# Two transformer layers with convolution, neighbourhood attention, differential attention and feed-forward

A Trainium2 kernel in Tile, and a series of changes to it. Each change is traced through the code, then its result is given.

The kernel runs `L = 2` layers over 512 tokens, with most activations held as channel blocks on the 128 partitions. `weights` loads a weight block by DMA, ScalarE and VectorE split it into high and low halves, and `mm3` multiplies the halves on TensorE in three products that accumulate in PSUM, whose banks are tagged "mm", "sc", "tr" or "av". TensorE keeps code order under `manual_schedule`; `chunk` calls `tick` at every fourth chunk, and `tick` starts queued attention units, which continue in stages marked by their `yield` values. The other engines are ordered by the dependencies between tile accesses, and `bufs` and `pbufs` set how many tiles of a tag can be live. The feed-forward part works through 22 blocks in three `PARTS`, with a block product scheme in `seven`, and adds the down projection to the residual `x`.

## The inputs

The reference program's inputs, by name, type and shape:

~~~text
x: float32 [1, 512, 1024]
p: float32 [2, 1, 512, 256]
norm_mix: float32 [2, 1024]
w_in: float32 [2, 1024, 7168]
lam_q1: float32 [2, 64]
lam_k1: float32 [2, 64]
lam_q2: float32 [2, 64]
lam_k2: float32 [2, 64]
subln_g: float32 [2, 128]
conv_w: float32 [2, 31, 1, 512]
conv_b: float32 [2, 512]
cln_g: float32 [2, 512]
cln_b: float32 [2, 512]
rpb: float32 [2, 8, 15, 31]
w_br_a: float32 [2, 512, 1024]
w_br_b: float32 [2, 512, 1024]
w_br_c: float32 [2, 512, 1024]
w_o: float32 [2, 1024, 1024]
norm_ffn: float32 [2, 1024]
w_ffn_gate: float32 [2, 1024, 2816]
w_ffn_up: float32 [2, 1024, 2816]
w_ffn_down: float32 [2, 2816, 1024]
norm_ple: float32 [2, 1024]
w_ple_in: float32 [2, 256, 1024]
w_ple_gate: float32 [2, 1024, 1024]
norm_final: float32 [1024]
~~~

## The kernel

This version passes the check below. Parts that the changes do not touch are left out, as marked.

~~~python
import math
import numpy as np
import concourse.bass as bass
import concourse.bacc as bacc
import concourse.tile as tile
from concourse import mybir
from concourse.bass_utils import run_bass_kernel_spmd
from concourse.masks import make_identity
F32 = mybir.dt.float32
F32R = mybir.dt.float32r
I32 = mybir.dt.int32
AF = mybir.ActivationFunctionType
ALU = mybir.AluOpType
AX = mybir.AxisListType
PSUM = bass.MemoryType.PSUM
DRAM = bass.MemoryType.DRAM
P = 128
L = 2
S = 512
GW = 64
GR = 8
D = 1024
KD = 8
HA = 4
HC = 8
CB = 512
CON3W = 31
HALO = CON3W // 2
NA_KR = 8
NA_KC = 16
NW = 448
KEYS = ((0, 192), (64, 256), (192, 256), (320, 192))
PLE = 256
DFF = 2816
NFB = DFF // P
PARTS = (range(0, 8), range(8, 15), range(15, 22))
EPS = 1e-6
OFF_QA, OFF_KA, OFF_VA, OFF_GLU = 0, 512, 1024, 1536
OFF_QC, OFF_KC, OFF_VC, OFF_G = 2560, 3072, 3584, 4096
FILL = -1.0e30
PAR_L = 8 + 8 + 8 + 1 + 4 + 4 + 4 + 4 * CON3W
PAR = L * PAR_L + 8
WARM = 8
BG = dict(glu=2, natten=1, values=3, diff=1, gatec=2, branchc=2, gateb=4, mergea=4, mergea2=2)
FIRST = (["v"] * 4 + ["pt"] * 2 + ["y", "b"], ["y"] * 5 + ["pt"] * 2 + ["b"])
EARLY = 6
QUARTERS = (2, 4, 6)
ORDER = (0, 2, 4, 6, 1, 3, 5, 7)
GAP = 144
HIGH = 200
WAIT = 3
SOON = 20
VALW = 2
BACC = dict(dynamic_dma_scratch_size=1024)
def lam_init(i):
    return 0.8 - 0.6 * math.exp(-0.3 * i)
class Net:
# ... lines 58 to 71 left out
    def run(self, gen):
        e = [self.now, gen, self.phase]
        self.live.append(e)
        self.step(e)
        return e
# ... lines 77 to 84 left out
    def tick(self):
# ... lines 86 to 89 left out
        if self.queue and max(self.free, self.queue[0][0]) <= self.now:
# ... lines 91 to 94 left out
            self.phase = old
    def later(self, gen, delay, gap):
        self.queue.append((self.now + delay, gen, self.phase, gap))
    def drain(self, e):
        while e in self.live:
            self.step(e)
    def chunk(self):
        self.chunks += 1
        if self.chunks % 4 == 0:
            self.tick()
    def ready(self, fn):
        if self.rb is not None:
            fn()
        else:
            self.wait.append((self.phase, fn))
    def nm(self, s):
        self.uid += 1
        return f"{self.phase}_{s}_{self.uid}"
    def sb(self, tag, shape, dt=F32, bufs=None):
        return self.pool.tile(shape, dt, name=self.nm(tag), tag=tag, bufs=bufs or self.bufs[tag])
    def parts_of(self, tag, shape, n, dt=F32):
        t = self.sb(tag, [P, n, *shape], dt)
        return [t[:, k] for k in range(n)]
    def ps(self, tag, shape=(P, 512), dt=F32):
        return self.psum.tile(list(shape), dt, name=self.nm(tag), tag=tag, bufs=self.pbufs[tag])
    def act(self, out, in_, func, table=None, **kw):
        i = self.nc.scalar.activation(out, in_, func, **kw)
        if table is not None:
            if table != self.act_set:
                self.act_prev, self.act_now, self.act_set = self.act_now, [], table
            for q in self.act_prev:
                self.tc.add_manual_dep(
                    i.ins, q,
                    mybir.DependencyInfo(mybir.DependencyClass.NoSync, mybir.DependencyReason.DATA),
                    reason="table",
                )
            self.act_now.append(i.ins.name)
        return i
    def tt(self, out, a, b, op):
        return self.nc.vector.tensor_tensor(out, a, b, op)
    def stt(self, out, a, s, b, op0, op1):
        return self.nc.vector.scalar_tensor_tensor(out, a, s, b, op0, op1)
    def split(self, hi, lo, src):
        self.act(hi, src, AF.Copy)
        return self.tt(lo, src, hi.bitcast(F32), ALU.subtract)
    def weights(self, ap, n):
        with self.tc.high_priority(offset=min(self.w_ahead, self.tc.cur_priority - self.p0)):
            raw = self.sb("wr", [P, 1024])
            hi = self.sb("wh", [P, 1024], F32R)
            lo = self.sb("wl", [P, 1024], F32R)
            self.nc.sync.dma_start(raw[:, :n], ap[:, :n])
            self.low = self.split(hi[:, :n], lo[:, :n], raw[:, :n])
        return hi, lo
    def mm3(self, out, wh, wl, ah, al, first, last):
        mm = self.nc.tensor.matmul
        mm(out, wh, ah, start=first, stop=False)
        mm(out, wh, al, start=False, stop=False)
        mm(out, wl, ah, start=False, stop=last)
    def gemm(self, out, ap, acts, first=True, last=True):
        n = len(acts)
        for o in range(0, n, 8):
            c = min(8, n - o)
            wh, wl = self.weights(ap[:, o * P:(o + c) * P], c * P)
            for k in range(c):
                s = slice(k * P, (k + 1) * P)
                h = self.halves(acts[o + k])
                self.mm3(out, wh[:, s], wl[:, s], h[0], h[1],
                         first and o + k == 0, last and o + k == n - 1)
                self.chunk()
    def pair(self, outs, aps, acts):
        n = len(acts)
        ws = [self.weights(ap, n * P) for ap in aps]
        for ks in (range(n - 1), (n - 1,)):
            for out, (wh, wl) in zip(outs, ws):
                for k in ks:
                    s = slice(k * P, (k + 1) * P)
                    self.mm3(out, wh[:, s], wl[:, s], *self.halves(acts[k]), k == 0, k == n - 1)
                    self.chunk()
    def norm(self, sq, n, waits, done, spread=True, eps=None):
        nc = self.nc
        yield waits[0]
        st = self.ps("tr", (P, 4, P))
        for c in range(4):
            nc.tensor.transpose(st[:, c, :], sq[:, c * P:(c + 1) * P], self.ident)
        with self.tc.high_priority(offset=min(200, self.tc.cur_priority - self.p0) if n == D and self.p0 is not None else 0):
            sm = self.sb("sm", [P, 4])
            nc.vector.tensor_reduce(out=sm, in_=st, op=ALU.add, axis=AX.X)
            ms = self.sb("sm", [P, 4])
            if eps is None:
                nc.vector.tensor_scalar(ms, sm, 1.0 / n, EPS, ALU.mult, ALU.add)
            else:
                self.stt(ms, sm, 1.0 / n, eps, ALU.mult, ALU.add)
            col = self.sb("rc", [P, 4])
            nc.gpsimd.tensor_tensor(col, ms, self.power, ALU.pow)
        yield waits[1]
        bc = self.ps("tr", (P, 4, P))
        for c in range(4):
            nc.tensor.transpose(bc[:, c, :], col[:, c:c + 1].to_broadcast([P, P]), self.ident)
        bc = bc.rearrange("p a b -> p (a b)")
        done(col, self.spread(bc) if spread else bc)
    def rows(self, col, rb):
        self.col, self.rb = col, rb
        wait, self.wait = self.wait, []
        for ph, fn in wait:
            old, self.phase = self.phase, ph
            fn()
# ... lines 201 to 204 left out
    def scaled(self, xs):
        for k, x in enumerate(xs):
            yield 1
            self.tt(x, x, self.rb, ALU.mult)
            self.hs.append(self.operand(x, self.par(self.i, "mix", k), "h"))
    def main_norm(self, sq, waits=(2, 2), x=None):
        self.col = self.rb = None
        self.xin, self.hs = x, []
        self.run(self.norm(sq, D, waits, self.rows))
    def spread(self, bc):
        r = self.sb("rb", [P, 512])
        self.act(r, bc, AF.Copy)
        return r
    def operand(self, x, g, h):
# ... lines 219 to 225 left out
        return h
    def halves(self, h):
        return h if isinstance(h, tuple) else (h[:, 0, :], h[:, 1, :])
    def norm_chunk(self, k, x, g, tag, st):
        if k == KD - 1:
            self.sumsq(k, x, st)
        h = self.operand(x, g, tag)
        if k < KD - 1:
            self.sumsq(k, x, st)
        return h
# ... lines 236 to 243 left out
    def build(self):
        nc, tc, a = self.nc, self.tc, self.a
        self.bufs = dict(wr=3, wh=3, wl=3, h=8, qk=2, kh=2, v=4, pt=2, y=5, z=5, x=4, t=7, rp=4,
                         e=4, a=3, r=2, rb=1, ss=1, sm=8, rc=4, b=2, s=8)
        self.bg, self.w_ahead = BG, 400
        self.pbufs = dict(mm=3, sc=2, tr=2, av=1)
        with tc.tile_pool(name="sb", bufs=1) as self.pool, \
                tc.tile_pool(name="ps", bufs=1, space=PSUM) as self.psum, \
                tc.tile_pool(name="dr", bufs=1, space=DRAM) as dram:
            xs = dram.tile([KD, P, 512], F32, name="xs")
            self.pis = dram.tile([KD, P, 512], F32, name="pis")
            with tc.manual_schedule(engines={mybir.EngineType.PE}):
                h = self.opening()
                xsrc = a["xT"]
                for i in range(L):
                    h = self.layer(i, h, xsrc, xs)
                    xsrc = xs
    def opening(self):
        nc, a = self.nc, self.a
        self.p0 = None
        self.parts = self.sb("par", [P, PAR], bufs=1)
        self.small()
        xc = [t for _ in range(KD // 2) for t in self.parts_of("x", [512], 2)]
        raws = [self.sb(tag, [P, 512]) for tag in ("rp", "e") for _ in range(4)]
        head = self.sb("a", [P, KD + P])
        nc.sync.dma_start(head, a["head"])
        nc.scalar.dma_start(xc[0], a["xT"][0])
        nc.sync.dma_start(raws[0], a["w_0"][0])
        self.consts()
        warm = self.ps("av")
        for _ in range(WARM):
            nc.tensor.matmul(warm, self.zero_r, self.zero_r[:, None, :].to_broadcast([P, 4, P]),
                             start=True, stop=True)
        his = [t[:, o:o + 512] for t in [self.sb("y", [P, 1024], F32R) for _ in range(4)]
               for o in (0, 512)]
        los = [t[:, o:o + 512] for _ in range(2) for t in self.parts_of("qk", [1024], 2, F32R)
               for o in (0, 512)]
        self.first = [self.ps(tag) for tag in ("mm", "mm", "mm", "sc")]
        h, st = [], []
        self.i, self.phase = 0, "glu"
        for k in range(KD):
            if k:
                nc.sync.dma_start(xc[k], a["xT"][k])
                nc.sync.dma_start(raws[k], a["w_0"][k])
            if k == 3:
                nc.sync.dma_start(self.parts, a["par"])
            hi, lo = his[k], los[k]
            if k == 0:
                first = head[:, KD:]
                nc.vector.tensor_copy(hi[:, :P], first)
                self.tt(lo[:, :P], first, hi[:, :P].bitcast(F32), ALU.subtract)
            h.append(self.operand(xc[k], head[:, k:k + 1], FIRST[0][k]))
            c = slice(0 if k else P, 512)
            self.split(hi[:, c], lo[:, c], raws[k][:, c])
            ah, al = self.halves(h[k])
            if k == 0:
                self.opening_products(hi, lo, ah, al)
            for m, ps in enumerate(self.first if k else ()):
                s = slice(m * P, m * P + P)
                self.mm3(ps, hi[:, s], lo[:, s], ah, al, False, k == KD - 1)
            if k:
                self.sumsq(k - 1, xc[k - 1], st)
            if k == KD - 1:
                self.sumsq(k, xc[k], st)
                self.main_norm(st[0], (1, 1), xc)
            self.tick()
        self.p0 = self.tc.cur_priority
        return h
    def opening_products(self, hi, lo, ah, al):
        mm = self.nc.tensor.matmul
        cols = [slice(m * P, m * P + P) for m in range(len(self.first))]
# ... lines 315 to 322 left out
    def small(self):
# ... lines 324 to 331 left out
        self.sb("gap", [P, GAP], bufs=1)
    def par(self, i, name, k=0):
        off = {"mix": 0, "ffn": 8, "ple": 16, "sub": 24, "cb": 25, "lg": 29, "lb": 33, "cw": 37}
        c = L * PAR_L + k if name == "fin" else i * PAR_L + off[name] + k
        return self.parts[:, c:c + 1]
# ... lines 337 to 349 left out
    def lambdas(self):
        nc, a = self.nc, self.a
        lv = self.sb("t", [P, 2, 2 * L * 64])
        nc.sync.dma_start(lv, a["lam"])
        pr = self.sb("t", [P, 2 * L, 64])
        self.tt(pr, lv[:, 0, :].rearrange("p (a b) -> p a b", b=64),
                lv[:, 1, :].rearrange("p (a b) -> p a b", b=64), ALU.mult)
        ls = self.sb("lam", [P, 2 * L], bufs=1)
        nc.vector.tensor_reduce(out=ls, in_=pr, op=ALU.add, axis=AX.X)
        self.act(ls, ls, AF.Exp, table="exp")
        self.nlam = self.sb("nlam", [P, L], bufs=1)
        self.tt(self.nlam, ls[:, 0:L], ls[:, L:2 * L], ALU.subtract)
        self.subg = self.sb("subg", [P, L], bufs=1)
        for i in range(L):
            v = self.nlam[:, i:i + 1]
            nc.vector.tensor_scalar(v, v, lam_init(i), -1.0, ALU.add, ALU.mult)
            nc.vector.tensor_scalar(self.subg[:, i:i + 1], self.par(i, "sub"),
                                    1.0 - lam_init(i), None, ALU.mult)
    def layer(self, i, h, xsrc, xs):
        self.i, self.h = i, h
        zs, cs = [], []
        self.todo = self.taps(zs, cs)
        self.glu(zs)
        if i == 0:
            self.lambdas()
        yc, ya, yb = [], [], []
        sn, sd = {}, {}
        self.natten_in(0, sn, yc)
        self.drain(self.renorm)
        self.h = self.hs
        self.natten_v(sn)
        last = self.glu_last(zs)
        self.natten_in(1, sn, yc)
        next(last)
        self.natten_in(2, sn, yc)
        next(last)
        self.natten_in(3, sn, yc)
        acc, gb = [], []
        self.diff_in(0, sd, ya)
        self.diff_v(0, sd)
        self.diff_in(1, sd, ya)
        self.gate_c(acc, 0)
        self.diff_v(1, sd)
        self.diff_in(2, sd, ya)
        self.diff_in(3, sd, ya)
        for m in range(1, KD):
            self.gate_c(acc, m)
        for m in range(2):
            self.gate_b(gb, m, AF.Copy, None)
        for g in acc + gb:
            self.act(g, g, AF.Sigmoid, table="sigmoid")
        self.branch_c(acc, yc)
        for m in range(2, 4):
            self.gate_b(gb, m, AF.Sigmoid, "sigmoid")
        self.merge_a(ya, acc)
        conv = self.run(self.conv(cs, yb))
        pairs = self.inputs()
        for m in range(4, KD):
            self.gate_b(gb, m, AF.Sigmoid, "sigmoid")
            for n in ((0, 1), (2,), (3,), ())[m - 4]:
                self.input_block(pairs, n)
        self.drain(conv)
        mg = self.merge_b(yb, acc, gb)
        ws = self.pair_weights(4)
        x, h = self.w_o(mg, xsrc)
        self.input_pair(ws, pairs, 4)
        h = self.ffn(h, x)
        return self.ple(h, x, xs, self.inputs())
    def proj(self, col0, tag="mm"):
        if self.first:
            return self.first.pop(0)
        ps = self.ps(tag)
        self.gemm(ps, self.a["w_in"][self.i, col0 // P], self.h)
        return ps
    def glu(self, zs):
        self.phase = "glu"
        if not self.first:
            self.first = [self.ps("mm") for _ in range(2)]
            self.pair(self.first, [self.a["w_in"][self.i, (OFF_GLU + o) // P] for o in (CB, 0)], self.h)
        nc = self.nc
        for j in range(3):
            sg, ta = self.sb("t", [P, 512]), self.sb("t", [P, 512])
            z = self.sb("z", [P, GW + 2 * HALO, GR])
            zs.append(z)
            pg = self.proj(OFF_GLU + CB + j * P, "sc" if self.i == 0 and j == 2 else "mm")
            def gate(pg=pg, sg=sg):
                self.tt(sg, pg, self.rb, ALU.mult)
                self.act(sg, sg, AF.Sigmoid, table="sigmoid")
            self.ready(gate)
            pa = self.proj(OFF_GLU + j * P)
            def value(j=j, pa=pa, sg=sg, ta=ta, z=z):
                self.tt(ta, pa, self.rb, ALU.mult)
                zc = self.gated(z, ta, sg)
                if j:
                    self.background(zc, self.bg["glu"])
            self.ready(value)
    def gated(self, z, a, g):
# ... lines 447 to 452 left out
        return zc
    def glu_last(self, zs):
        self.phase = "glu"
        sg = self.sb("t", [P, 512])
        z = self.sb("z", [P, GW + 2 * HALO, GR])
        self.act(sg, self.proj(OFF_GLU + CB + 3 * P), AF.Sigmoid, table="sigmoid")
        yield
        self.phase = "glu"
        self.gated(z, self.proj(OFF_GLU + 3 * P), sg)
        zs.append(z)
        yield
    def taps(self, zs, cs):
        for j, z in enumerate(zs):
            zf = z.rearrange("p a b -> p (a b)")
            c = self.sb("z", [P, 512])
            cs.append(c)
            for d in range(CON3W):
                w = self.par(self.i, "cw", j * CON3W + d)
                src = zf[:, d * GR:d * GR + 512]
                if d == 0:
                    yield self.nc.vector.tensor_scalar(c, src, w, self.par(self.i, "cb", j),
                                                       ALU.mult, ALU.add)
                else:
                    yield self.stt(c, src, w, c, ALU.mult, ALU.add)
    def background(self, after, n):
        ph, self.phase = self.phase, "conv"
        for _ in range(n):
            i = next(self.todo, None)
            if i is not None:
                self.tc.add_manual_dep(
                    i.ins, after.ins.name,
                    mybir.DependencyInfo(mybir.DependencyClass.NoSync, mybir.DependencyReason.DATA),
                    reason="background")
        self.phase = ph
    def conv(self, cs, ys):
        self.phase = "conv"
        nc, i = self.nc, self.i
# ... lines 490 to 505 left out
        def done(col, rb):
            for j, c in enumerate(cs):
                self.tt(c, c, rb, ALU.mult)
                sg = self.sb("t", [P, 512])
                self.act(sg, c, AF.Sigmoid, table="sigmoid",
                         scale=self.par(i, "lg", j), bias=self.par(i, "lb", j))
                self.nc.vector.tensor_scalar(c, c, self.par(i, "lg", j), self.par(i, "lb", j),
                                             ALU.mult, ALU.add)
                if j % 2 == 0:
                    two = self.parts_of("qk", [2, 512], 2, F32R)
                y = two[j % 2]
                self.tt(c, c, sg, ALU.mult)
                self.split(y[:, 0, :], y[:, 1, :], c)
                ys.append(y)
        yield from self.norm(st[0], CB, (3, 1), done)
    def values(self, ap, half):
        mm = self.nc.tensor.matmul
        accs = [self.ps("mm") for _ in range(2)]
        for o in range(0, KD, 2):
            wh, wl = self.weights(ap[:, o * 512:(o + 2) * 512], 1024)
            for k in (o, o + 1):
                s = slice((k - o) * 512, (k - o + 1) * 512)
                for t, out in enumerate(accs):
                    hi, lo = (a[:, (2 * half + t) * P:(2 * half + t + 1) * P] for a in self.halves(self.h[k]))
                    mm(out, hi, wh[:, s], start=k == 0, stop=False)
                    mm(out, hi, wl[:, s], start=False, stop=False)
                    mm(out, lo, wh[:, s], start=False, stop=k == KD - 1)
                    self.chunk()
        vs = []
        for acc in accs:
            v = self.sb("v", [P, 2, 512], F32R)
            self.split(v[:, 0], v[:, 1], acc)
            vs.append(v)
        return vs
    def natten_in(self, pr, st, ys):
        self.phase = "natten"
        st4 = self.sb("qk", [P, 4, 512], F32R)
        k2 = self.sb("x", [P, 2, 512], F32R)
        for s, off in enumerate((OFF_QC, OFF_KC)):
            ps = self.proj(off + pr * P)
            f = 1.0 if s else 0.125
            nat, low = self.sb("kh", [P, 512], F32R), self.sb("t", [P, 512], F32R)
            if pr == 0:
                t = low.bitcast(F32)
                self.stt(t, ps, f, self.rb, ALU.mult, ALU.mult)
                ps, f = t, 1.0
            self.act(nat, ps, AF.Copy, scale=f)
            self.background(self.stt(low, ps, f, nat.bitcast(F32), ALU.mult, ALU.subtract),
                            self.bg["natten"])
            self.stack(nat, low, st4[:, 2 * s:2 * s + 2], k2 if s else None)
        ys.append(self.sb("y", [P, 2, 512], F32R))
        for u in range(2):
            self.later(self.natten_unit(pr, u, st4, k2, st, ys[pr]), 6 if pr == 3 else 5 if pr else 11, 2)
    def stack(self, nat, low, one, two):
        for n, part in enumerate((nat, low)):
            for st, r in ((one, 64 * n), (two, 64 - 64 * n)):
                for u in range(2):
                    if st is not None:
                        self.nc.sync.dma_start(st[r:r + 64, u].bitcast(F32),
                                               part[64 * u:64 * u + 64].bitcast(F32))
    def natten_v(self, st):
# ... lines 567 to 594 left out
        st["v"] = [w.rearrange("p a b c -> p (a b c)") for w in (*vs, *ends)]
    def natten_unit(self, pr, u, st4, k2, st, y):
        nc, i = self.nc, self.i
        mm = nc.tensor.matmul
# ... lines 599 to 654 left out
        av = self.ps(("av", "mm")[u])
        def values(c, v, p, first=False, last=False):
            mm(av[:, c], v, p, start=first, stop=last, skip_group_check=True)
        for k in range(2):
# ... lines 659 to 667 left out
        self.tt(y[rs, 1], y[rs, 1].bitcast(F32), av[ro], ALU.add)
    def gate_c(self, acc, m):
        self.phase = "gatec"
        ps = self.proj(OFF_G + 2 * D + m * P)
        if m % 2 == 0:
            acc += self.parts_of("x", [512], 2)
        self.background(self.act(acc[m], ps, AF.Copy), self.bg["gatec"])
    def branch_c(self, acc, ys):
        self.phase = "branchc"
        for m in range(KD):
            ps = self.ps("mm")
            self.gemm(ps, self.a["w_br_c"][self.i, m], ys)
            self.background(self.tt(acc[m], acc[m], ps, ALU.mult), self.bg["branchc"])
    def merge_a(self, ys, acc):
        self.phase = "mergea"
        for m in range(KD):
            ps = self.proj(OFF_G + m * P)
            g = self.sb("t", [P, 512])
            self.background(self.act(g, ps, AF.Sigmoid, table="sigmoid"), self.bg["mergea"])
            pb = self.ps("mm")
            self.gemm(pb, self.a["w_br_a"][self.i, m], ys)
            self.tt(g, g, pb, ALU.mult)
            self.background(self.tt(acc[m], acc[m], g, ALU.add), self.bg["mergea2"])
    def gate_b(self, gs, m, func, table):
        self.phase = "gateb"
        ps = self.proj(OFF_G + D + m * P)
        if m == 0:
            gs += [self.sb("kh", [P, 512]) for _ in range(2)]
        elif m % 2 == 0:
            gs += self.parts_of("v", [512], 2)
        self.background(self.act(gs[m], ps, func, table=table), self.bg["gateb"])
    def merge_b(self, ys, acc, gs):
        self.phase = "mergeb"
        out = []
        for m in range(KD):
            pb = self.ps("mm")
            self.gemm(pb, self.a["w_br_b"][self.i, m], ys)
            self.tt(gs[m], gs[m], pb, ALU.mult)
            self.tt(acc[m], acc[m], gs[m], ALU.add)
            mg = self.sb("y" if m < 5 else "v", [P, 2, 512], F32R)
            self.split(mg[:, 0, :], mg[:, 1, :], acc[m])
            out.append(mg)
        return out
    def scores(self, out, st4, k2, u, qs, ks):
        for n, st in enumerate((st4[:, 2 + u], k2[:, u])):
            self.nc.tensor.matmul(out, st4[:, u, qs], st[:, ks], start=n == 0, stop=n == 1)
    def diff_in(self, head, st, ys):
        self.phase = "diff"
        if head == 0:
            st["tabs"] = []
            for t in range(2):
                c = self.sb("r", [P, 512])
                self.nc.sync.dma_start(c, self.a["rope"][t])
                st["tabs"].append(c)
        st4 = self.sb("qk", [P, 4, 512], F32R)
        k2 = self.sb("x", [P, 2, 512], F32R)
        for s, off in enumerate((OFF_QA, OFF_KA)):
            ps = self.proj(off + head * P)
            raw, rot = self.sb("rp", [P, 512]), self.sb("rp", [P, 512])
            self.act(raw, ps, AF.Copy, scale=1.0 if s else 0.125)
            for b in range(4):
                o = b ^ 1
                self.nc.sync.dma_start(rot[32 * b:32 * b + 32], raw[32 * o:32 * o + 32])
            self.background(self.tt(raw, raw, st["tabs"][0], ALU.mult), self.bg["diff"])
            self.tt(rot, rot, st["tabs"][1], ALU.mult)
            self.tt(raw, raw, rot, ALU.add)
            nat, low = self.sb("kh", [P, 512], F32R), raw.bitcast(F32R)
            self.split(nat, low, raw)
            self.stack(nat, low, st4[:, 2 * s:2 * s + 2], k2 if s else None)
        box = dict(s0=self.sb("sm", [P, 4]))
        for qt in range(4):
            self.later(self.diff_unit(head, qt, st4, k2, st, box, ys), 6 if head else 9, 2)
    def diff_v(self, g, st):
        self.phase = "diff"
        st["v", g] = self.values(self.a["w_va"][self.i], g)
    def diff_unit(self, head, qt, st4, k2, st, box, ys):
        nc, i = self.nc, self.i
        half, t = qt // 2, qt % 2
        box[qt] = self.probs(st4, k2, qt, box["s0"])
        if t == 0:
            return
        yield 3
        ats = [box[2 * half], box[2 * half + 1]]
        pps = []
        for kp in range(2):
            pt = self.ps("tr", (P, 2, 256))
            for u in range(2):
                for t in range(2):
                    kc = 2 * kp + u
                    nc.tensor.transpose(pt[:, u, t * P:(t + 1) * P],
                                        ats[t][:, kc * P:(kc + 1) * P], self.ident)
            pp = self.sb("pt", [P, 2, 2, 256], F32R)
            self.split(pp[:, 0], pp[:, 1], pt)
            pps.append(pp)
        yield 2
        if half == 0:
            box["av"] = self.ps("av")
        av = box["av"]
        cs = slice(head * P, head * P + P)
        for kp in range(2):
            for u in range(2):
                v = st["v", kp][u]
                self.mm3(av[:, half * 256:half * 256 + 256], v[:, 0, cs], v[:, 1, cs],
                         pps[kp][:, 0, u], pps[kp][:, 1, u], kp * 2 + u == 0, kp * 2 + u == 3)
        if half == 0:
            return
        eps = self.sb("sm", [P, 4])
        self.stt(eps, box["s0"], EPS, box["s0"], ALU.mult, ALU.mult)
        o = self.sb("t", [P, 512])
        sq = self.sb("ss", [P, 512])
        self.act(sq, av, AF.Square)
        self.act(o, av, AF.Copy, scale=self.subg[:, i:i + 1])
        def done(col, bc):
            self.tt(o, o, bc, ALU.mult)
            y = self.sb("y", [P, 2, 512], F32R)
            self.split(y[:, 0, :], y[:, 1, :], o)
            ys.append(y)
        yield from self.norm(sq, P, (1, 2), done, spread=False, eps=eps)
    def probs(self, st4, k2, qt, s0):
        nc, i = self.nc, self.i
        qs = slice(qt * P, (qt + 1) * P)
        m = self.sb("s", [P, 10])
        es = []
        for u in range(2):
            sc = self.ps("sc")
            self.scores(sc, st4, k2, u, qs, slice(0, 512))
            nc.vector.tensor_reduce(out=m[:, u:u + 1], in_=sc, op=ALU.max, axis=AX.X, negate=True)
            e = self.sb("e" if u else "a", [P, 512])
            self.act(e, sc, AF.Exp, table="exp", bias=m[:, u:u + 1],
                     accum_out=m[:, 3:4] if u else s0[:, qt:qt + 1])
            es.append(e)
        nc.vector.reciprocal(m[:, 4:5], m[:, 3:4])
        self.stt(m[:, 5:6], m[:, 4:5], self.nlam[:, i:i + 1], s0[:, qt:qt + 1],
                 ALU.mult, ALU.mult)
        self.stt(es[0], es[1], m[:, 5:6], es[0], ALU.mult, ALU.add)
        return es[0]
    def w_o(self, mg, xsrc):
# ... lines 805 to 807 left out
        for m in range(KD):
            if m % 2 == 0:
                two = self.parts_of("x", [512], 2)
            xo = two[m % 2]
            self.nc.sync.dma_start(xo, xsrc[m])
            if m == 0:
                both = [self.ps("mm") for _ in range(2)]
                self.pair(both, self.a["w_o"][self.i, 0:2], mg)
            if m < 2:
                ps = both[m]
            else:
                ps = self.ps("mm")
                self.gemm(ps, self.a["w_o"][self.i, m], mg)
            self.tt(xo, xo, ps, ALU.add)
            h.append(self.norm_chunk(m, xo, self.par(self.i, "ffn", m), "h", st))
            xs.append(xo)
            if m == 4:
                self.mark = self.low_x
            if m in QUARTERS:
                self.four.append(self.quarters(xs, h, QUARTERS.index(m)))
        self.four.append(self.quarters(xs, h, 3))
# ... lines 829 to 858 left out
    def seven(self, wg, wu, bs, tags, spare, md, first, fb):
        nc = self.nc
        with self.tc.high_priority(offset=min(self.w_ahead, self.tc.cur_priority - self.p0)):
# ... lines 862 to 872 left out
            ws = {}
            def halve(hi, lo, src, names):
                i = self.split(hi, lo, src)
                for q, name in enumerate(names):
                    c = slice(q * 512, q * 512 + 512)
                    ws[name] = (hi[:, c], lo[:, c])
                return i
            wide = lambda: (self.sb("wh", [P, 1024], F32R), self.sb("wl", [P, 1024], F32R))
            i = halve(*wide(), g, ("a11", "a12"))
            if fb == 1:
                self.behind(i, self.held)
            low = halve(self.sb("kh", [P, 512], F32R), self.sb("a", [P, 512], F32R), a22, ("a22",))
            halve(*wide(), sums[0], ("s1", "s2"))
            i = self.tt(s3, s1, a22, ALU.add)
            self.behind(i, low)
            if first or fb < 3:
                self.behind(i, self.held if fb else self.mark)
            self.tt(s4, s3, g[:, up], ALU.add)
            halve(*spare, sums[1], ("s3", "s4"))
        A, C, Q = (self.ps(t, (P, 2, 256)) for t in tags)
        def product(out, w, b, first):
            wh, wl = ws[w]
            mm = nc.tensor.matmul
            for k in range(4):
                c = slice(k * P, k * P + P)
                bh, bl = bs[k][b]
                mm(out, wh[:, c], bh, start=first and k == 0, stop=False, skip_group_check=True)
                mm(out, wh[:, c], bl, start=False, stop=False, skip_group_check=True)
                mm(out, wl[:, c], bh, start=False, stop=k == 3, skip_group_check=True)
            self.chunk2()
        o = self.sb("t", [P, 2, 256])
        p1, p4 = o[:, 0], o[:, 1]
        p5 = self.sb("a", [P, 256])
        gg, uu = self.sb("t", [P, 2, 256]), self.sb("t", [P, 2, 256])
        head = fb == 0
        product(A[:, 0], "a11", "b11", True)
        self.act(p1, A[:, 0], AF.Copy)
        if head:
            product(Q[:, 1], "a12", "b21", True)
            product(C[:, 0], "s4", "b22", True)
        product(Q[:, 0], "a22", "t4", True)
        self.act(p4, Q[:, 0], AF.Copy)
        five = C[:, int(head)]
        product(five, "s2", "t1", True)
        self.flush(self.act(p5, five, AF.Copy))
        if not head:
            product(A[:, 0], "a12", "b21", False)
        product(Q[:, 0], "s1", "t3", False)
        product(A[:, 1], "s3", "t2", True)
        if head:
            self.tt(gg[:, 0], Q[:, 1], p1, ALU.add)
            self.tt(gg[:, 1], C[:, 0], p5, ALU.add)
        else:
            product(C[:, 0], "s4", "b22", False)
        rb = self.rb.rearrange("p (a b) -> p a b", a=2)
        self.tt(p5, p4, p5, ALU.subtract)
        self.tt(gg[:, 0], gg[:, 0] if head else A[:, 0], rb[:, 0], ALU.mult)
        self.tt(p1, A[:, 1], p1, ALU.subtract)
        self.tt(uu[:, 0], p1, Q[:, 0], ALU.subtract)
        self.tt(uu[:, 1], uu[:, 0], p5, ALU.add)
        self.tt(gg[:, 1], gg[:, 1] if head else C[:, 0], p1, ALU.subtract)
        self.tt(gg[:, 1], gg[:, 1], rb[:, 1], ALU.mult)
        def rest(then):
            i = self.act(gg, gg, AF.Silu, table="silu")
            if then is not None:
                self.behind(i, then)
            self.tt(gg, gg, uu, ALU.mult)
            self.held = self.split(*self.halves(md), gg.rearrange("p a b -> p (a b)"))
        self.pending.append(rest)
    def behind(self, i, then):
        self.tc.add_manual_dep(
            i.ins, then.ins.name,
            mybir.DependencyInfo(mybir.DependencyClass.NoSync, mybir.DependencyReason.DATA),
            reason="order",
        )
    def flush(self, then=None):
        while self.pending:
            self.pending.pop(0)(then)
    def chunk2(self):
        self.halfs += 1
        if self.halfs % 2 == 0:
            self.tick()
    def ffn(self, h, x):
# ... lines 956 to 963 left out
        for part in PARTS:
            mids = []
            for f, fb in enumerate(part):
                tags = (("mm", "mm", "mm"), ("sc", "sc", "av"))[fb % 2]
                md = md8[f]
                mids.append(md)
                wg, wu = self.a["w_fg"][i, fb], self.a["w_fu"][i, fb]
                self.seven(wg, wu, bs, tags, spare[fb % 2], md, part[0] and f < 2, fb)
            self.flush()
            down = [self.a["w_fd"][i, m][:, part[0] * P:(part[-1] + 1) * P] for m in range(KD)]
            two = [self.ps(("mm", "sc")[fb % 2 == 0]) for _ in range(2)]
            self.pair(two, down[:2], mids)
            for m in range(KD):
                if m < 2:
                    ps = two[m]
                else:
                    ps = self.ps("mm")
                    self.gemm(ps, down[m], mids)
                d = self.sb("t", [P, 512])
                self.tt(d, ps, self.rb, ALU.mult)
                self.tt(x[m], x[m], d, ALU.add)
                if part is PARTS[-1]:
                    if m in (0, 2):
                        qk = self.parts_of("qk", [2, 512], 2, F32R)
                    hn.append(self.norm_chunk(m, x[m], self.par(i, "ple", m),
                                              qk[m % 2] if m < 4 else "z", st))
        self.main_norm(st[0])
        return hn
    def inputs(self):
        self.phase = "pin"
        pairs = []
        for k in range(2):
            r = self.sb("t", [P, 512])
            self.nc.sync.dma_start(r, self.a["pT"][self.i, k])
            hi, lo = self.sb("e", [P, 512], F32R), self.sb("e", [P, 512], F32R)
            self.split(hi, lo, r)
            pairs.append((hi, lo))
        return pairs
    def input_block(self, pairs, m):
        self.phase = "pin"
        ps = self.ps("sc")
        self.gemm(ps, self.a["w_pi"][self.i, m], pairs)
        o = self.sb("t", [P, 512])
        self.act(o, ps, AF.Copy)
        self.nc.sync.dma_start(self.pis[m], o)
# ... lines 1009 to 1031 left out
    def embedded(self, m):
        t = self.sb("a", [P, 512])
        self.nc.sync.dma_start(t, self.pis[m])
        return t
    def ple(self, h, x, xs, pairs):
        self.phase = "ple"
        nc, i = self.nc, self.i
# ... lines 1039 to 1053 left out
            def gate(pg=pg, g=g):
                self.tt(g, pg, self.rb, ALU.mult)
                self.act(g, g, AF.Sigmoid, table="sigmoid")
# ... lines 1057 to 1078 left out
    def gains(self):
# ... lines 1080 to 1084 left out
        self.act(self.gain, o.rearrange("p a b -> p (a b)"), AF.Copy)
    def final(self, h, x, pairs, hn, most):
        nc, i, mm = self.nc, self.i, self.nc.tensor.matmul
        def side_by_side(src, k0, n):
            raw = self.sb("wr", [P, n, 2, P])
            hi, lo = self.sb("wh", [P, n, 2 * P], F32R), self.sb("wl", [P, n, 2 * P], F32R)
# ... lines 1091 to 1099 left out
        rows = [self.sb("y", [P, D]) for _ in range(4)]
        def products(out, ws, acts, t, ks):
            ts = slice(t * P, (t + 1) * P)
            for k in ks:
# ... lines 1104 to 1107 left out
                mm(out, lo[:, ts], ws[k][0], start=False, stop=z)
        def turn(tag, src, t):
            o = self.ps(tag, (P, 4, P))
            for u, a in enumerate(src):
                nc.tensor.transpose(o[:, u], a[:, t * P:(t + 1) * P], self.ident)
            return o.rearrange("p a b -> p (a b)")
# ... lines 1114 to 1145 left out
        def inputs(t):
            pis.append(self.ps("sc", (P, 256)))
            products(pis[t], wi, pairs, t, range(2))
        def chunks(t):
            pair.append(turn("tr", (hn[4], hn[5], x[0], x[1]), t))
# ... lines 1151 to 1188 left out
def _halves(w):
    b = _blocks(w).reshape(L, NFB, P, KD, P)
    return np.ascontiguousarray(b[:, :, :, ORDER]).reshape(L, NFB, P, D)
def _blocks(w):
    k, m = w.shape[-2:]
    lead = w.shape[:-2]
    n = len(lead)
    w = w.reshape(*lead, k // P, P, m // P, P)
    w = w.transpose(*range(n), n + 2, n + 1, n, n + 3)
    return np.ascontiguousarray(w).reshape(*lead, m // P, P, (k // P) * P)
def _wide(w):
    w = w.reshape(L, KD, P, 512).transpose(0, 2, 1, 3)
    return np.ascontiguousarray(w).reshape(L, P, KD * 512)
def _cols(v):
    v = v.reshape(-1, v.shape[-1])
    return v.reshape(v.shape[0], -1, P).transpose(2, 0, 1).reshape(P, -1)
def _token_order():
    t = np.arange(S)
    return (t % GR) * GW + t // GR
def _rope_tables():
    inv = np.float32(1.0) / (10000.0 ** (np.arange(0, 64, 2) / 64)).astype(np.float32)
# ... lines 1210 to 1231 left out
def _first(w):
    c = [OFF_GLU + (0 if m % 2 else CB) + m // 2 * P for m in range(4)]
    w = np.concatenate([w[:, o:o + P] for o in c], axis=1)
    return np.ascontiguousarray(w).reshape(KD, P, 4 * P)
def _layout(v):
# ... lines 1237 to 1248 left out
    return {
        "xT": np.ascontiguousarray(f["x"][0][n].T).reshape(KD, P, S),
        "pT": np.ascontiguousarray(f["p"][:, 0][:, n].transpose(0, 2, 1)).reshape(L, 2, P, S),
        "par": np.ascontiguousarray(np.concatenate(par, axis=1)),
        "lam": np.ascontiguousarray(np.broadcast_to(lam.reshape(1, 2, 2 * L * 64), (P, 2, 2 * L * 64))),
        "rope": _rope_tables(),
        "bias": _bias_tiles(f["rpb"]),
        "head": np.ascontiguousarray(np.concatenate([_cols(f["norm_mix"][0]), w_0[0, :, :P]], axis=1)),
        "w_0": w_0,
        "w_in": _blocks(w_in),
        "w_va": _wide(w_in[:, :, OFF_VA:OFF_VA + 512]),
        "w_vc": _wide(w_in[:, :, OFF_VC:OFF_VC + 512]),
        "w_br_a": _blocks(f["w_br_a"]),
        "w_br_b": _blocks(f["w_br_b"]),
        "w_br_c": _blocks(f["w_br_c"]),
        "w_o": _blocks(f["w_o"]),
        "w_fg": _halves(f["w_ffn_gate"]),
# ... lines 1266 to 1270 left out
def kernel(**inputs):
    arrays = _layout(inputs)
    nc = bacc.Bacc("TRN2", target_bir_lowering=False, num_devices=1, **BACC)
    a = {n: nc.dram_tensor(n, x.shape, mybir.dt.from_np(x.dtype), kind="ExternalInput").ap()
         for n, x in arrays.items()}
    a["out"] = nc.dram_tensor("out", (S, D), F32, kind="ExternalOutput").ap()
# ... lines 1277 to 1284 left out
~~~

## The check

Each version is built for the chip and then run in the instruction-level simulator with its race detector on. The run must end, and the outputs must be finite and agree with the reference within bounds. A version can fail by a data race (a PSUM bank conflict among them), a semaphore race, a deadlock, NaN or inf, wrong values, a read of memory that it has not written, or a refusal by the build. The simulator fills memory that was never written with NaN and refuses most reads of bytes that still belong to an earlier tile. Tile gives a tile its slot at its first write; tiles of one tag take their slots in the order in which the code first writes them, while other ready work may be reordered; a deadlock over slots is found when the kernel is built.

## Change 1, to the kernel above

~~~diff
--- before.py
+++ after.py
@@ -389,8 +389,8 @@
         self.diff_v(0, sd)
         self.diff_in(1, sd, ya)
         self.gate_c(acc, 0)
+        self.diff_in(2, sd, ya)
         self.diff_v(1, sd)
-        self.diff_in(2, sd, ya)
         self.diff_in(3, sd, ya)
         for m in range(1, KD):
             self.gate_c(acc, m)
@@ -518,23 +518,32 @@
                 self.split(y[:, 0, :], y[:, 1, :], c)
                 ys.append(y)
         yield from self.norm(st[0], CB, (3, 1), done)
-    def values(self, ap, half):
+    def values(self, ap, parts):
         mm = self.nc.tensor.matmul
-        accs = [self.ps("mm") for _ in range(2)]
-        for o in range(0, KD, 2):
-            wh, wl = self.weights(ap[:, o * 512:(o + 2) * 512], 1024)
-            for k in (o, o + 1):
-                s = slice((k - o) * 512, (k - o + 1) * 512)
-                for t, out in enumerate(accs):
-                    hi, lo = (a[:, (2 * half + t) * P:(2 * half + t + 1) * P] for a in self.halves(self.h[k]))
-                    mm(out, hi, wh[:, s], start=k == 0, stop=False)
-                    mm(out, hi, wl[:, s], start=False, stop=False)
-                    mm(out, lo, wh[:, s], start=False, stop=k == KD - 1)
+        accs = [self.ps("mm", (P, 2, 256)) for _ in range(2)]
+        for o in range(0, KD, 4):
+            wh, wl = self.weights(ap[:, o * 256:(o + 4) * 256], 1024)
+            both = [(k, t) for k in range(o, o + 4) for t in range(4)]
+            if o == 0:
+                both.sort(key=lambda kt: kt[1] // 2)
+            for n, (k, t) in enumerate(both):
+                s = slice((k - o) * 256, (k - o + 1) * 256)
+                out = accs[t // 2][:, t % 2, :]
+                ts = slice(t * P, (t + 1) * P)
+                mm(out, self.h[k][:, 0, ts], wh[:, s], start=k == 0 and t % 2 == 0,
+                   stop=False, skip_group_check=True)
+                mm(out, self.h[k][:, 0, ts], wl[:, s], start=False, stop=False,
+                   skip_group_check=True)
+                mm(out, self.h[k][:, 1, ts], wh[:, s], start=False,
+                   stop=k == KD - 1 and t % 2 == 1, skip_group_check=True)
+                if n % 2:
                     self.chunk()
         vs = []
         for acc in accs:
             v = self.sb("v", [P, 2, 512], F32R)
-            self.split(v[:, 0], v[:, 1], acc)
+            for t in range(2):
+                for hi, lo, a in parts(v[:, t], acc[:, t]):
+                    self.split(hi, lo, a)
             vs.append(v)
         return vs
     def natten_in(self, pr, st, ys):
@@ -691,9 +700,7 @@
     def gate_b(self, gs, m, func, table):
         self.phase = "gateb"
         ps = self.proj(OFF_G + D + m * P)
-        if m == 0:
-            gs += [self.sb("kh", [P, 512]) for _ in range(2)]
-        elif m % 2 == 0:
+        if m % 2 == 0:
             gs += self.parts_of("v", [512], 2)
         self.background(self.act(gs[m], ps, func, table=table), self.bg["gateb"])
     def merge_b(self, ys, acc, gs):
@@ -736,10 +743,10 @@
             self.stack(nat, low, st4[:, 2 * s:2 * s + 2], k2 if s else None)
         box = dict(s0=self.sb("sm", [P, 4]))
         for qt in range(4):
-            self.later(self.diff_unit(head, qt, st4, k2, st, box, ys), 6 if head else 9, 2)
+            self.later(self.diff_unit(head, qt, st4, k2, st, box, ys), 6 if head else 7, 2)
     def diff_v(self, g, st):
         self.phase = "diff"
-        st["v", g] = self.values(self.a["w_va"][self.i], g)
+        st["v", g] = self.values(self.a["w_va"][self.i, g], lambda v, a: ((v[:, 0:256], v[:, 256:512], a),))
     def diff_unit(self, head, qt, st4, k2, st, box, ys):
         nc, i = self.nc, self.i
         half, t = qt // 2, qt % 2
@@ -763,10 +770,10 @@
         if half == 0:
             box["av"] = self.ps("av")
         av = box["av"]
-        cs = slice(head * P, head * P + P)
+        cs = slice((head % 2) * P, (head % 2) * P + P)
         for kp in range(2):
             for u in range(2):
-                v = st["v", kp][u]
+                v = st["v", head // 2][kp][:, u].rearrange("p (a b) -> p a b", a=2)
                 self.mm3(av[:, half * 256:half * 256 + 256], v[:, 0, cs], v[:, 1, cs],
                          pps[kp][:, 0, u], pps[kp][:, 1, u], kp * 2 + u == 0, kp * 2 + u == 3)
         if half == 0:
@@ -1196,6 +1203,9 @@
     w = w.reshape(*lead, k // P, P, m // P, P)
     w = w.transpose(*range(n), n + 2, n + 1, n, n + 3)
     return np.ascontiguousarray(w).reshape(*lead, m // P, P, (k // P) * P)
+def _vblocks(w):
+    w = w.reshape(L, KD, P, 2, 256).transpose(0, 3, 2, 1, 4)
+    return np.ascontiguousarray(w).reshape(L, 2, P, KD * 256)
 def _wide(w):
     w = w.reshape(L, KD, P, 512).transpose(0, 2, 1, 3)
     return np.ascontiguousarray(w).reshape(L, P, KD * 512)
@@ -1256,7 +1266,7 @@
         "head": np.ascontiguousarray(np.concatenate([_cols(f["norm_mix"][0]), w_0[0, :, :P]], axis=1)),
         "w_0": w_0,
         "w_in": _blocks(w_in),
-        "w_va": _wide(w_in[:, :, OFF_VA:OFF_VA + 512]),
+        "w_va": _vblocks(w_in[:, :, OFF_VA:OFF_VA + 512]),
         "w_vc": _wide(w_in[:, :, OFF_VC:OFF_VC + 512]),
         "w_br_a": _blocks(f["w_br_a"]),
         "w_br_b": _blocks(f["w_br_b"]),
~~~

The change makes `values` produce two heads' columns for all four token tiles, moves `diff_v(1, sd)` behind `diff_in(2, sd, ya)`, and puts the first `gate_b` tiles under "v". Two things are to be checked: whether the two column groups sharing each `accs` bank accumulate correctly with one `start` per bank, and whether each "v" slot `gate_b` takes is released by `diff_unit` reads that do not wait on `gate_b`.

Each `accs` tile is `(P, 2, 256)` in fp32, one 2 KiB bank, and holds two token tiles. At `o == 0` the stable sort by `kt[1] // 2` puts (k, t) = (0, 0) first in one bank and (0, 2) first in the other; `start` is true only there. It clears the whole bank's written-bits. By the Trainium skill (PSUM — Partial Sum Buffer) a matmul without it overwrites where a bit is clear and adds where it is set. So (0, 1) and (0, 3) overwrite once, and every column group sums 8 × 3 products.

Tag "v" has four slots, two for `st["v", 0]` and two for `st["v", 1]`. With `st["v", head // 2]`, heads 0 and 1 alone read the first pair. Counting ticks from the end of `diff_in(1, sd, ya)`, 112 chunks put `gate_b` m = 0 at tick 28. Head 1's units start at 7, 9, 11 and 13, and `yield 3` plus `yield 2` put its last reads at 18. Head 3's fall at 34, inside `branch_c`, before `gate_b` m = 2. TensorE keeps code order, so every read precedes the `gate_b` that takes its slot.

Verdict: it passes the check.

Result: the version passed the check.

## Change 2, on top of change 1

~~~diff
--- before.py
+++ after.py
@@ -541,9 +541,7 @@
         vs = []
         for acc in accs:
             v = self.sb("v", [P, 2, 512], F32R)
-            for t in range(2):
-                for hi, lo, a in parts(v[:, t], acc[:, t]):
-                    self.split(hi, lo, a)
+            self.split(v[:, 0], v[:, 1], acc)
             vs.append(v)
         return vs
     def natten_in(self, pr, st, ys):
~~~

The change replaces the per-tile splits through `parts` in `values` with one split of the whole `acc` into `v[:, 0]` and `v[:, 1]`. Two things are to be checked: whether the high and low halves lie in `v` where `diff_unit` reads them through `[:, u].rearrange`, and whether the operands of `split` have shapes that the build accepts together.

`acc` is `(P, 2, 256)`: columns 0 to 255 belong to token tile 2·kp, columns 256 to 511 to tile 2·kp + 1. The single `self.split(v[:, 0], v[:, 1], acc)` puts the high parts of both tiles into `v[:, 0]` and the low parts of both into `v[:, 1]`. `diff_unit` takes `[:, u].rearrange("p (a b) -> p a b", a=2)` and passes `v[:, 0, cs]` as high half and `v[:, 1, cs]` as low half of tile 2·kp + u. For u = 0 it therefore gets the high parts of tile 2·kp and, as its low half, the high parts of tile 2·kp + 1. For u = 1 it gets only the low remainders of both tiles.

The operands have 512 elements per partition on each side. The Trainium skill (SBUF — State Buffer) describes an operand by its own start address and step/count pairs, so `[P, 512]` and `[P, 2, 256]` stream element for element, and the kernel runs to its end.

`mm3` then weights tile 2·kp + 1 with the probabilities of tile 2·kp and nearly drops its own. `av` is finite but wrong at full size in every head.

Verdict: it gives wrong values.

Result: the version gave wrong values.

~~~text
output 0 (1, 512, 1024): relative error 1.032e+00 (under 2e-2 is asked for); farthest at (0, 265, 511): 6.724912166595459 for -8.528721809387207
~~~

## Change 3, on top of change 1

~~~diff
--- before.py
+++ after.py
@@ -389,8 +389,8 @@
         self.diff_v(0, sd)
         self.diff_in(1, sd, ya)
         self.gate_c(acc, 0)
+        self.diff_v(1, sd)
         self.diff_in(2, sd, ya)
-        self.diff_v(1, sd)
         self.diff_in(3, sd, ya)
         for m in range(1, KD):
             self.gate_c(acc, m)
@@ -749,35 +749,27 @@
         st["v", g] = self.values(self.a["w_va"][self.i, g], lambda v, a: ((v[:, 0:256], v[:, 256:512], a),))
     def diff_unit(self, head, qt, st4, k2, st, box, ys):
         nc, i = self.nc, self.i
-        half, t = qt // 2, qt % 2
-        box[qt] = self.probs(st4, k2, qt, box["s0"])
-        if t == 0:
+        box[qt] = self.probs(st4, k2, qt, box["s0"], "ab"[(4 * head + qt) % 5 % 2])
+        if qt < 3:
             return
         yield 3
-        ats = [box[2 * half], box[2 * half + 1]]
-        pps = []
-        for kp in range(2):
-            pt = self.ps("tr", (P, 2, 256))
-            for u in range(2):
-                for t in range(2):
-                    kc = 2 * kp + u
-                    nc.tensor.transpose(pt[:, u, t * P:(t + 1) * P],
-                                        ats[t][:, kc * P:(kc + 1) * P], self.ident)
-            pp = self.sb("pt", [P, 2, 2, 256], F32R)
-            self.split(pp[:, 0], pp[:, 1], pt)
-            pps.append(pp)
-        yield 2
-        if half == 0:
-            box["av"] = self.ps("av")
-        av = box["av"]
+        av = self.ps("av")
         cs = slice((head % 2) * P, (head % 2) * P + P)
         for kp in range(2):
+            pps = []
+            for u in range(2):
+                kc = 2 * kp + u
+                pt = self.ps("tr", (P, 4, P))
+                for t in range(4):
+                    nc.tensor.transpose(pt[:, t], box[t][:, kc * P:(kc + 1) * P], self.ident)
+                pp = self.sb("pt", [P, 2, 512], F32R)
+                self.split(pp[:, 0], pp[:, 1], pt.rearrange("p a b -> p (a b)"))
+                pps.append(pp)
+            yield 1
             for u in range(2):
                 v = st["v", head // 2][kp][:, u].rearrange("p (a b) -> p a b", a=2)
-                self.mm3(av[:, half * 256:half * 256 + 256], v[:, 0, cs], v[:, 1, cs],
-                         pps[kp][:, 0, u], pps[kp][:, 1, u], kp * 2 + u == 0, kp * 2 + u == 3)
-        if half == 0:
-            return
+                self.mm3(av, v[:, 0, cs], v[:, 1, cs], pps[u][:, 0], pps[u][:, 1],
+                         kp + u == 0, kp + u == 2)
         eps = self.sb("sm", [P, 4])
         self.stt(eps, box["s0"], EPS, box["s0"], ALU.mult, ALU.mult)
         o = self.sb("t", [P, 512])
@@ -790,7 +782,7 @@
             self.split(y[:, 0, :], y[:, 1, :], o)
             ys.append(y)
         yield from self.norm(sq, P, (1, 2), done, spread=False, eps=eps)
-    def probs(self, st4, k2, qt, s0):
+    def probs(self, st4, k2, qt, s0, tag):
         nc, i = self.nc, self.i
         qs = slice(qt * P, (qt + 1) * P)
         m = self.sb("s", [P, 10])
@@ -799,7 +791,7 @@
             sc = self.ps("sc")
             self.scores(sc, st4, k2, u, qs, slice(0, 512))
             nc.vector.tensor_reduce(out=m[:, u:u + 1], in_=sc, op=ALU.max, axis=AX.X, negate=True)
-            e = self.sb("e" if u else "a", [P, 512])
+            e = self.sb("e" if u else tag, [P, 512])
             self.act(e, sc, AF.Exp, table="exp", bias=m[:, u:u + 1],
                      accum_out=m[:, 3:4] if u else s0[:, qt:qt + 1])
             es.append(e)
~~~

The change makes `diff_unit` transpose and multiply all four query tiles of a head at once, spreads the `probs` results over tags "a" and "b", and moves `diff_v(1, sd)` ahead of `diff_in(2, sd, ya)`. Two things are to be checked: whether the "a" and "b" slots suffice for every `box` tile until its last transpose, and whether `av` sums all four key blocks as one accumulation group.

`"ab"[(4 * head + qt) % 5 % 2]` yields a, b, a, b, a over five consecutive calls, which matches `a=3` and `b=2`. Within each tag, call n reuses the slot of call n − 5. For `qt` 1 to 3 that is a tile of the previous head, whose `qt` 3 unit issues all its transposes 3 and 4 ticks after its start. With a gap of 2, the next head's `qt` 1 unit starts 4 ticks or more after that same start. Its two scores fit the two "sc" banks, and `qt` 2, which needs another, starts 2 ticks later. TensorE therefore reaches the releasing transposes before anything stalls behind a missing slot.

`av` is one bank of 512 fp32 columns, and each product covers all 512 queries. `kp + u == 0` holds only for block (0, 0) and `kp + u == 2` only for (1, 1). The four key blocks make 12 matmuls with one start at the front and one stop at the end. The `kp` 0 products read both "pt" tiles before the `kp` 1 splits reuse them, and work issued between the stages uses other banks. The sum is one group.

Verdict: it passes the check.

Result: the version passed the check.

## Change 4, on top of change 3

~~~diff
--- before.py
+++ after.py
@@ -389,8 +389,8 @@
         self.diff_v(0, sd)
         self.diff_in(1, sd, ya)
         self.gate_c(acc, 0)
+        self.diff_in(2, sd, ya)
         self.diff_v(1, sd)
-        self.diff_in(2, sd, ya)
         self.diff_in(3, sd, ya)
         for m in range(1, KD):
             self.gate_c(acc, m)
@@ -791,7 +791,7 @@
             sc = self.ps("sc")
             self.scores(sc, st4, k2, u, qs, slice(0, 512))
             nc.vector.tensor_reduce(out=m[:, u:u + 1], in_=sc, op=ALU.max, axis=AX.X, negate=True)
-            e = self.sb("e" if u else tag, [P, 512])
+            e = self.sb("e" if u else "a", [P, 512])
             self.act(e, sc, AF.Exp, table="exp", bias=m[:, u:u + 1],
                      accum_out=m[:, 3:4] if u else s0[:, qt:qt + 1])
             es.append(e)
~~~

The change moves `diff_v(1, sd)` behind `diff_in(2, sd, ya)` and allocates the first tile of every `probs` call under tag "a" alone. Two things are to be checked: whether `st["v", 1]` is set before head 2's `diff_unit` reads it, and whether the "a" slots suffice for all `box` tiles that must be live together until the transposes of a head.

`diff_v(1, sd)` directly follows `diff_in(2, sd, ya)`. Its `values` call makes two passes of 8 chunks, 4 ticks in all, while head 2's units carry a delay of 6 and touch `st["v", 1]` only after `yield 3`. The values are set before they are read.

Tag "a" has three slots. Every `probs` call now takes one and returns it as `box[qt]`, and units with `qt < 3` return without transposing. Head 0's `qt` 0, 1 and 2 fill all three slots. The `qt` 3 unit writes its scores into "sc", and its first exp needs a fourth "a" slot.

A slot is released by the last transpose of its tile, at kc = 3. TensorE keeps code order, and the kc = 0 loop `for t in range(4)` ends with `box[3]`, the tile that exp has to write; kc = 1 to 3 stand behind it. The exp waits for a slot, the slot for the transposes, the transposes for the exp. Head 1's first unit, queued between, stalls likewise: with `sc=2`, one bank awaits head 0's exp and one its own. The circle is closed.

Verdict: it deadlocks.

Result: the version deadlocked.

~~~text
DeadlockException: Deadlock detected!
Tile ffn_r_887_4727 (needed by I-4731, InstDMACopy from kernel.py::869) is waiting for a slot of tag 'r' of pool 'sb' (bufs=2); all of that tag's slots are held by diff_r_239_1315, diff_r_240_1317.
Tile diff_a_359_2015 (needed by I-2016, InstActivation from kernel.py::121) is waiting for a slot of tag 'a' of pool 'sb' (bufs=3); all of that tag's slots are held by diff_a_321_1815, diff_a_335_1897, diff_a_347_1950.
Tile diff_wh_419_2345 (needed by I-2348, InstActivation from kernel.py::121) is waiting for a slot of tag 'wh' of pool 'sb' (bufs=3); all of that tag's slots are held by diff_wh_370_2065, diff_wh_383_2152, diff_wh_403_2269.
[cut]
~~~

## Change 5, on top of change 1

~~~diff
--- before.py
+++ after.py
@@ -145,12 +145,13 @@
             self.nc.sync.dma_start(raw[:, :n], ap[:, :n])
             self.low = self.split(hi[:, :n], lo[:, :n], raw[:, :n])
         return hi, lo
-    def mm3(self, out, wh, wl, ah, al, first, last):
+    def mm3(self, out, wh, wl, ah, al, first, last, onto=False):
         mm = self.nc.tensor.matmul
-        mm(out, wh, ah, start=first, stop=False)
-        mm(out, wh, al, start=False, stop=False)
-        mm(out, wl, ah, start=False, stop=last)
-    def gemm(self, out, ap, acts, first=True, last=True):
+        first = first and not onto
+        mm(out, wh, ah, start=first, stop=False, skip_group_check=onto)
+        mm(out, wh, al, start=False, stop=False, skip_group_check=onto)
+        mm(out, wl, ah, start=False, stop=last, skip_group_check=onto)
+    def gemm(self, out, ap, acts, onto=False):
         n = len(acts)
         for o in range(0, n, 8):
             c = min(8, n - o)
@@ -159,16 +160,16 @@
                 s = slice(k * P, (k + 1) * P)
                 h = self.halves(acts[o + k])
                 self.mm3(out, wh[:, s], wl[:, s], h[0], h[1],
-                         first and o + k == 0, last and o + k == n - 1)
+                         o + k == 0, o + k == n - 1, onto)
                 self.chunk()
-    def pair(self, outs, aps, acts):
+    def pair(self, outs, aps, acts, onto=False):
         n = len(acts)
         ws = [self.weights(ap, n * P) for ap in aps]
         for ks in (range(n - 1), (n - 1,)):
             for out, (wh, wl) in zip(outs, ws):
                 for k in ks:
                     s = slice(k * P, (k + 1) * P)
-                    self.mm3(out, wh[:, s], wl[:, s], *self.halves(acts[k]), k == 0, k == n - 1)
+                    self.mm3(out, wh[:, s], wl[:, s], *self.halves(acts[k]), k == 0, k == n - 1, onto)
                     self.chunk()
     def norm(self, sq, n, waits, done, spread=True, eps=None):
         nc = self.nc
@@ -252,6 +253,7 @@
                 tc.tile_pool(name="dr", bufs=1, space=DRAM) as dram:
             xs = dram.tile([KD, P, 512], F32, name="xs")
             self.pis = dram.tile([KD, P, 512], F32, name="pis")
+            self.xp = dram.tile([KD, P, 512], F32, name="xp")
             with tc.manual_schedule(engines={mybir.EngineType.PE}):
                 h = self.opening()
                 xsrc = a["xT"]
@@ -826,6 +828,7 @@
                 ps = self.ps("mm")
                 self.gemm(ps, self.a["w_o"][self.i, m], mg)
             self.tt(xo, xo, ps, ALU.add)
+            self.nc.sync.dma_start(self.xp[m], xo)
             h.append(self.norm_chunk(m, xo, self.par(self.i, "ffn", m), "h", st))
             xs.append(xo)
             if m == 4:
@@ -978,24 +981,34 @@
                 self.seven(wg, wu, bs, tags, spare[fb % 2], md, part[0] and f < 2, fb)
             self.flush()
             down = [self.a["w_fd"][i, m][:, part[0] * P:(part[-1] + 1) * P] for m in range(KD)]
-            two = [self.ps(("mm", "sc")[fb % 2 == 0]) for _ in range(2)]
-            self.pair(two, down[:2], mids)
+            onto = part is not PARTS[0]
+            two = [self.bank(("mm", "sc")[fb % 2 == 0], x, m, part) for m in range(2)]
+            self.pair(two, down[:2], mids, onto)
             for m in range(KD):
                 if m < 2:
                     ps = two[m]
                 else:
-                    ps = self.ps("mm")
-                    self.gemm(ps, down[m], mids)
+                    ps = self.bank("mm", x, m, part)
+                    self.gemm(ps, down[m], mids, onto)
+                if part is not PARTS[-1]:
+                    self.act(x[m], ps, AF.Copy)
+                    continue
                 d = self.sb("t", [P, 512])
                 self.tt(d, ps, self.rb, ALU.mult)
                 self.tt(x[m], x[m], d, ALU.add)
-                if part is PARTS[-1]:
-                    if m in (0, 2):
-                        qk = self.parts_of("qk", [2, 512], 2, F32R)
-                    hn.append(self.norm_chunk(m, x[m], self.par(i, "ple", m),
-                                              qk[m % 2] if m < 4 else "z", st))
+                if m in (0, 2):
+                    qk = self.parts_of("qk", [2, 512], 2, F32R)
+                hn.append(self.norm_chunk(m, x[m], self.par(i, "ple", m),
+                                          qk[m % 2] if m < 4 else "z", st))
         self.main_norm(st[0])
         return hn
+    def bank(self, tag, x, m, part):
+        ps = self.ps(tag)
+        if part is not PARTS[0]:
+            self.act(ps, x[m], AF.Copy)
+        if part is PARTS[-1]:
+            self.nc.sync.dma_start(x[m], self.xp[m])
+        return ps
     def inputs(self):
         self.phase = "pin"
         pairs = []
~~~

The change keeps the feed-forward partial sums in `x[m]`, copies them into PSUM through `bank` so that later parts accumulate with `start=False`, and saves the residual in `self.xp`. Two things are to be checked: whether `self.xp[m]` holds the residual before `x[m]` is overwritten and until it is reloaded, and whether the written-bits are set over all 512 columns of each bank that `onto` matmuls accumulate into.

`w_o` finishes `xo` and saves it with `self.nc.sync.dma_start(self.xp[m], xo)`. `self.act(x[m], ps, AF.Copy)` writes the tile that this DMA reads, so it waits. In the last part `bank` copies `x[m]` to PSUM before reloading it from `self.xp[m]`, which is written once a layer. The residual is kept.

Part 1 ends with `fb` = 14, so `two` takes "sc" banks, last used by `fb` = 13 as `A` and `C`. There `product(A[:, 1], "s3", "t2", True)` starts anew and clears the bank's bits, leaving columns 256 to 511 set. `C` is written only through `C[:, 0]`, leaving 0 to 255. The three "mm" banks from `fb` = 14 are half set too; `Q` has only `Q[:, 0]`.

`bank` seeds them with `self.act(ps, x[m], AF.Copy)`. The Trainium skill (PSUM — Partial Sum Buffer) states that ScalarE writes leave the bits alone and that a matmul without the first flag overwrites where a bit is clear. In 256 columns of each bank's first use, m = 0 to 4, the products replace the seed, and part 0's sum is lost.

Verdict: it gives wrong values.

Result: the version gave wrong values.

~~~text
output 0 (1, 512, 1024): relative error 6.331e-01 (under 2e-2 is asked for); farthest at (0, 127, 268): -0.3317563235759735 for -10.979118347167969
~~~
